# Look-ahead of the weight rounding and splitting on the Scalar and Vector engines, over the whole projection stream

A Trainium2 kernel in raw Bass, reviewed for correctness before it was run.

## The reference

~~~python
import jax, jax.numpy as jnp
from jax import lax
import numpy as np
D_MODEL = 2048
BATCH = 1
SEQ = 256
DEPTH = 1
MEM_LEN = 256
MLA_HEADS = 8
MLA_NOPE_DIM = 128
MLA_ROPE_DIM = 64
MLA_QK_DIM = MLA_NOPE_DIM + MLA_ROPE_DIM
MLA_V_DIM = 128
MLA_Q_RANK = 512
MLA_KV_RANK = 256
SB_HEADS = 8
SB_HEAD_DIM = 128
MLA_OUT = MLA_HEADS * MLA_V_DIM
SB_OUT = SB_HEADS * SB_HEAD_DIM
D_MIX = MLA_OUT + SB_OUT
IN_SPLITS = (MLA_Q_RANK,
             MLA_Q_RANK + MLA_KV_RANK,
             MLA_Q_RANK + MLA_KV_RANK + MLA_ROPE_DIM,
             MLA_Q_RANK + MLA_KV_RANK + MLA_ROPE_DIM + SB_OUT,
             MLA_Q_RANK + MLA_KV_RANK + MLA_ROPE_DIM + 2 * SB_OUT)
IN_COLS = MLA_Q_RANK + MLA_KV_RANK + MLA_ROPE_DIM + 3 * SB_OUT
MEM_HEADS = 4
MEM_HEAD_DIM = 128
N_GROUPS = 4
EXPERTS_PER_GROUP = 8
N_EXPERTS = N_GROUPS * EXPERTS_PER_GROUP
TOP_K = 2
D_EXPERT = 512
Q_BLOCK = 128
ROPE_THETA = 10000.0
EPS = 1e-6
kernel_name = "hymba_mla_stickbreaking_hiermoe_block"
def rms_norm(x, g):
    xf = x.astype(jnp.float32)
    y = xf * lax.rsqrt(jnp.mean(xf * xf, axis=-1, keepdims=True) + EPS)
    return (y * g.astype(jnp.float32)).astype(x.dtype)
def rotary_tables(positions):
    inv_freq = ROPE_THETA ** (-jnp.arange(0, MLA_ROPE_DIM, 2, dtype=jnp.float32) / MLA_ROPE_DIM)
    ang = positions.astype(jnp.float32)[..., None] * inv_freq
    return jnp.cos(ang), jnp.sin(ang)
def apply_rope(x, cos, sin):
    x1, x2 = jnp.split(x.astype(jnp.float32), 2, axis=-1)
    return jnp.concatenate([x1 * cos - x2 * sin, x2 * cos + x1 * sin], axis=-1).astype(x.dtype)
def to_blocks(t):
    b, s, h, d = t.shape
    return t.reshape(b, s // Q_BLOCK, Q_BLOCK, h, d).transpose(1, 0, 3, 2, 4)
def from_blocks(o):
    nb, b, h, blk, d = o.shape
    return o.transpose(1, 0, 3, 2, 4).reshape(b, nb * blk, h, d)
def mla_attention(q, k, v):
    s_len = q.shape[1]
    scale = MLA_QK_DIM ** -0.5
    k_pos = jnp.arange(s_len)
    def block(args):
        q_blk, bi = args
        s = jnp.einsum('bhqd,bkhd->bhqk', q_blk, k).astype(jnp.float32) * scale
        q_pos = bi * Q_BLOCK + jnp.arange(Q_BLOCK)
        mask = k_pos[None, :] <= q_pos[:, None]
        p = jax.nn.softmax(jnp.where(mask, s, -jnp.inf), axis=-1).astype(v.dtype)
        return jnp.einsum('bhqk,bkhd->bhqd', p, v)
    o = lax.map(block, (to_blocks(q), jnp.arange(s_len // Q_BLOCK)))
    return from_blocks(o)
def stick_breaking_attention(q, k, v):
    s_len = q.shape[1]
    scale = SB_HEAD_DIM ** -0.5
    k_pos = jnp.arange(s_len)
    def block(args):
        q_blk, bi = args
        z = jnp.einsum('bhqd,bkhd->bhqk', q_blk, k).astype(jnp.float32) * scale
        q_pos = bi * Q_BLOCK + jnp.arange(Q_BLOCK)
        mask = k_pos[None, :] < q_pos[:, None]
        log_beta = jax.nn.log_sigmoid(z)
        log_1m = jnp.where(mask, jax.nn.log_sigmoid(-z), 0.0)
        later = lax.cumsum(log_1m, axis=3, reverse=True) - log_1m
        a = jnp.where(mask, jnp.exp(log_beta + later), 0.0).astype(v.dtype)
        return jnp.einsum('bhqk,bkhd->bhqd', a, v)
    o = lax.map(block, (to_blocks(q), jnp.arange(s_len // Q_BLOCK)))
    return from_blocks(o)
def memory_cross_attention(h, mem_n, w_q, w_kv, w_o):
    b, s, _ = h.shape
    m = mem_n.shape[1]
    q = (h @ w_q).reshape(b, s, MEM_HEADS, MEM_HEAD_DIM)
    kv = (mem_n @ w_kv).reshape(b, m, 2, MEM_HEADS, MEM_HEAD_DIM)
    k, v = kv[:, :, 0], kv[:, :, 1]
    sc = jnp.einsum('bshd,bmhd->bhsm', q, k).astype(jnp.float32) * (MEM_HEAD_DIM ** -0.5)
    p = jax.nn.softmax(sc, axis=-1).astype(v.dtype)
    o = jnp.einsum('bhsm,bmhd->bshd', p, v).reshape(b, s, MEM_HEADS * MEM_HEAD_DIM)
    return o @ w_o
def hierarchical_moe(h, w_group, b_group, w_expert_router, b_expert, w_gate, w_up, w_down):
    b, s, d = h.shape
    t = h.reshape(b * s, d)
    group_prob = jax.nn.softmax((t @ w_group).astype(jnp.float32) + b_group.astype(jnp.float32), axis=-1)
    p_g, g_idx = lax.top_k(group_prob, 1)
    exp_logits = ((t @ w_expert_router).astype(jnp.float32) + b_expert.astype(jnp.float32)
                  ).reshape(-1, N_GROUPS, EXPERTS_PER_GROUP)
    sel_logits = jnp.einsum('tg,tge->te', jax.nn.one_hot(g_idx[:, 0], N_GROUPS, dtype=jnp.float32), exp_logits)
    p_e, e_idx = lax.top_k(jax.nn.softmax(sel_logits, axis=-1), TOP_K)
    p_e = p_e / jnp.sum(p_e, axis=-1, keepdims=True)
    gates = p_g * p_e
    expert_id = g_idx * EXPERTS_PER_GROUP + e_idx
    combine = jnp.einsum('tk,tke->te', gates,
                         jax.nn.one_hot(expert_id, N_EXPERTS, dtype=jnp.float32)).astype(h.dtype)
    a = jnp.einsum('td,edf->tef', t, w_gate)
    u = jnp.einsum('td,edf->tef', t, w_up)
    act = jax.nn.silu(a) * u * combine[:, :, None]
    y = jnp.einsum('tef,efd->td', act, w_down)
    return y.reshape(b, s, d)
def setup_inputs(seed: int = 0) -> dict:
    key = jax.random.key(seed)
    ks = jax.random.split(key, 26)
    f32 = jnp.float32
    L = DEPTH
    def w(k, shape, fan_in):
        return jax.random.normal(k, shape, f32) * (fan_in ** -0.5)
    def gain(k, shape):
        return 1.0 + 0.02 * jax.random.normal(k, shape, f32)
    return {
        "x": jax.random.normal(ks[0], (BATCH, SEQ, D_MODEL), f32),
        "mem": jax.random.normal(ks[1], (BATCH, MEM_LEN, D_MODEL), f32),
        "positions": jnp.broadcast_to(jnp.arange(SEQ, dtype=jnp.int32), (BATCH, SEQ)),
        "norm_mix": gain(ks[2], (L, D_MODEL)),
        "w_in": w(ks[3], (L, D_MODEL, IN_COLS), D_MODEL),
        "norm_q_lat": gain(ks[4], (L, MLA_Q_RANK)),
        "w_q_b": w(ks[5], (L, MLA_Q_RANK, MLA_HEADS * MLA_QK_DIM), MLA_Q_RANK),
        "norm_kv_lat": gain(ks[6], (L, MLA_KV_RANK)),
        "w_kv_b": w(ks[7], (L, MLA_KV_RANK, MLA_HEADS * (MLA_NOPE_DIM + MLA_V_DIM)), MLA_KV_RANK),
        "norm_mla_out": gain(ks[8], (L, MLA_OUT)),
        "norm_sb_out": gain(ks[9], (L, SB_OUT)),
        "w_out": w(ks[10], (L, D_MIX, D_MODEL), D_MIX),
        "norm_mem_x": gain(ks[11], (L, D_MODEL)),
        "norm_mem_src": gain(ks[12], (L, D_MODEL)),
        "w_mem_q": w(ks[13], (L, D_MODEL, MEM_HEADS * MEM_HEAD_DIM), D_MODEL),
        "w_mem_kv": w(ks[14], (L, D_MODEL, 2 * MEM_HEADS * MEM_HEAD_DIM), D_MODEL),
        "w_mem_o": w(ks[15], (L, MEM_HEADS * MEM_HEAD_DIM, D_MODEL), MEM_HEADS * MEM_HEAD_DIM),
        "norm_ffn": gain(ks[16], (L, D_MODEL)),
        "w_group": w(ks[17], (L, D_MODEL, N_GROUPS), D_MODEL),
        "b_group": 0.01 * jax.random.normal(ks[18], (L, N_GROUPS), f32),
        "w_expert_router": w(ks[19], (L, D_MODEL, N_EXPERTS), D_MODEL),
        "b_expert": 0.01 * jax.random.normal(ks[20], (L, N_EXPERTS), f32),
        "w_gate": w(ks[21], (L, N_EXPERTS, D_MODEL, D_EXPERT), D_MODEL),
        "w_up": w(ks[22], (L, N_EXPERTS, D_MODEL, D_EXPERT), D_MODEL),
        "w_down": w(ks[23], (L, N_EXPERTS, D_EXPERT, D_MODEL), D_EXPERT),
        "norm_final": gain(ks[24], (D_MODEL,)),
    }
def reference(x, mem, positions, norm_mix, w_in, norm_q_lat, w_q_b, norm_kv_lat, w_kv_b,
              norm_mla_out, norm_sb_out, w_out, norm_mem_x, norm_mem_src, w_mem_q, w_mem_kv,
              w_mem_o, norm_ffn, w_group, b_group, w_expert_router, b_expert, w_gate, w_up,
              w_down, norm_final):
    b, s, _ = x.shape
    cos, sin = rotary_tables(positions)
    for l in range(DEPTH):
        h = rms_norm(x, norm_mix[l])
        proj = h @ w_in[l]
        c_q, c_kv, k_pe, q_sb, k_sb, v_sb = jnp.split(proj, IN_SPLITS, axis=-1)
        q = (rms_norm(c_q, norm_q_lat[l]) @ w_q_b[l]).reshape(b, s, MLA_HEADS, MLA_QK_DIM)
        q_nope, q_pe = q[..., :MLA_NOPE_DIM], q[..., MLA_NOPE_DIM:]
        kv = (rms_norm(c_kv, norm_kv_lat[l]) @ w_kv_b[l]).reshape(b, s, MLA_HEADS, MLA_NOPE_DIM + MLA_V_DIM)
        k_nope, v_mla = kv[..., :MLA_NOPE_DIM], kv[..., MLA_NOPE_DIM:]
        q_pe = apply_rope(q_pe, cos[:, :, None, :], sin[:, :, None, :])
        k_pe = apply_rope(k_pe, cos, sin)
        q_mla = jnp.concatenate([q_nope, q_pe], axis=-1)
        k_mla = jnp.concatenate(
            [k_nope, jnp.broadcast_to(k_pe[:, :, None, :], (b, s, MLA_HEADS, MLA_ROPE_DIM))], axis=-1)
        o_mla = mla_attention(q_mla, k_mla, v_mla).reshape(b, s, MLA_OUT)
        o_sb = stick_breaking_attention(q_sb.reshape(b, s, SB_HEADS, SB_HEAD_DIM),
                                        k_sb.reshape(b, s, SB_HEADS, SB_HEAD_DIM),
                                        v_sb.reshape(b, s, SB_HEADS, SB_HEAD_DIM)).reshape(b, s, SB_OUT)
        mixed = jnp.concatenate([rms_norm(o_mla, norm_mla_out[l]), rms_norm(o_sb, norm_sb_out[l])], axis=-1)
        x = x + mixed @ w_out[l]
        mem_n = rms_norm(mem, norm_mem_src[l])
        x = x + memory_cross_attention(rms_norm(x, norm_mem_x[l]), mem_n, w_mem_q[l], w_mem_kv[l], w_mem_o[l])
        x = x + hierarchical_moe(rms_norm(x, norm_ffn[l]), w_group[l], b_group[l], w_expert_router[l],
                                 b_expert[l], w_gate[l], w_up[l], w_down[l])
    return rms_norm(x, norm_final)
_drawn_inputs = setup_inputs
def setup_inputs(seed=0):
    import zlib
    import numpy as np
    out = dict(_drawn_inputs(seed))
    spreads = {}
    factors = {'norm_q_lat': 3.866,
     'norm_kv_lat': 2.902,
     'norm_mla_out': 4.56,
     'norm_sb_out': 3.082,
     'norm_mem_x': 8.0,
     'norm_mem_src': 8.0,
     'norm_ffn': 2.733,
     'b_group': 4.755,
     'b_expert': 4.191,
     'norm_final': 2.841}
    for name, (base, spread) in spreads.items():
        noise = np.random.default_rng([zlib.crc32(name.encode()), seed]).standard_normal(out[name].shape)
        drawn = base * np.exp(spread * noise) if base else spread * noise
        out[name] = __import__('jax').numpy.asarray(drawn.astype(out[name].dtype))
    for name, factor in factors.items():
        out[name] = (out[name] * factor).astype(out[name].dtype)
    return out
~~~

## The kernel before

This version passed the check below.

Parts that the change does not touch are left out, as marked.

~~~python
from contextlib import ExitStack
import concourse.bass as bass
from concourse import mybir
F32 = mybir.dt.float32
F32R = mybir.dt.float32r
I32 = mybir.dt.int32
U32 = mybir.dt.uint32
ALU = mybir.AluOpType
ACT = mybir.ActivationFunctionType
AX = mybir.AxisListType.X
P = 128
SEQ, D = 256, 2048
TT = SEQ // P
KD = D // P
Q_RANK, KV_RANK, ROPE = 512, 256, 64
HEADS, HD = 8, 128
MEM_HEADS = 4
GROUPS, PER_GROUP = 4, 8
EXPERTS = GROUPS * PER_GROUP
FE = 512
SLOTS = 32
NJ = P // SLOTS
MAX_PASSES = SEQ // SLOTS
FIRST_PIECES = [(0, 2), (2, 4), (4, 8)]
AHEAD = 3
PASS_ROWS = EXPERTS * SLOTS
EPS = 1e-6
SC_MLA = float(HD + ROPE) ** -0.5
SC_SB = float(HD) ** -0.5
BLK = 3 * P
RING = 5
BY_GAIN = 3
X_PARTS = 4
EARLY_OUT = {5: 0, 6: 1, 7: 3}
LATE_OUT = {6: 2, 7: 4}
MIX_TURNS = [(2,), (3, 4), (5,), (6,), (7,), (), (), ()]
UK = 2
UN = 512
Q_LAT, KV_LAT, SB_Q, SB_K, SB_V, Q_PE, Q_NOPE, K_NOPE, V_MLA = 0, 1, 2, 4, 6, 8, 9, 11, 13
MEM_K, MEM_V, W_OUT, MEM_Q, MEM_O, CHUNKS = 15, 16, 17, 25, 26, 30
def chunk_tiles(c):
    if Q_PE <= c < K_NOPE:
        return Q_RANK // P
    if K_NOPE <= c < MEM_K:
        return KV_RANK // P
    if W_OUT <= c < MEM_Q:
        return HEADS
    return MEM_HEADS if c >= MEM_O else KD
def chunk_cols(c):
    return KV_RANK + ROPE if c == KV_LAT else UN
UNITS = []
# ... lines 52 to 56 left out
POS = {unit: n for n, unit in enumerate(UNITS)}
START = [POS[(c, 0)] for c in range(CHUNKS)]
DONE = [POS[(c, chunk_tiles(c) // UK - 1)] + 1 for c in range(CHUNKS)]
EARLY_AT = [START[W_OUT + 2] + 4 + 2 * n for n in range(12)] + [START[MEM_Q] + 5 + n for n in range(4)]
LATENT = [(c, i) for c in range(Q_PE, MEM_K) for i in range(chunk_tiles(c) // UK)]
MEM_UNITS = [(c, i) for c in (MEM_K, MEM_V) for i in range(KD // UK)]
OUT_PAIRS = [0, 1, 4, 2, 5, 6, 3, 7]
TURNED = [SB_Q, SB_Q + 1, SB_K, SB_K + 1, KV_LAT, Q_PE, Q_NOPE, Q_NOPE + 1, K_NOPE, K_NOPE + 1,
          MEM_K, MEM_Q]
BY_VECTOR = list(range(W_OUT, MEM_Q)) + list(range(MEM_O, CHUNKS))
SPLITS = [("mix", KD), ("q", 4), ("kv", 2), ("mem", KD), ("out", KD), ("memx", KD)]
# ... lines 68 to 72 left out
SPLIT_K = dict(SPLITS)
SPLIT_BANK = []
# ... lines 75 to 80 left out
def layer(nc, x, mem, positions, norm_mix, w_in, norm_q_lat, w_q_b, norm_kv_lat, w_kv_b,
# ... lines 82 to 86 left out
    def S(name):
        if name not in sems:
            sems[name] = ctx.enter_context(nc.semaphore(name))
        return sems[name]
    with ctx:
# ... lines 92 to 213 left out
        ps = [ctx.enter_context(nc.psum_tensor(f"ps{i}", [P, 512], F32)) for i in range(8)]
        def unit_src(c, i):
# ... lines 216 to 218 left out
            def headed(w, width, h0, nh, lo, hi):
                return w[0, rows, h0 * width:(h0 + nh) * width].rearrange(
                    "(k p) (h c) -> p k h c", p=P, c=width)[:, :, :, lo:hi]
            if MEM_K <= c <= MEM_V:
                return [cols(w_mem_kv, (c - MEM_K) * UN)]
            if c < Q_PE:
                n0 = {Q_LAT: 0, KV_LAT: Q_RANK}.get(c, Q_RANK + KV_RANK + ROPE + (c - SB_Q) * UN)
                return [cols(w_in, n0, chunk_cols(c))]
            if c == Q_PE:
# ... lines 228 to 232 left out
            if c < W_OUT:
                return [headed(w_kv_b, 2 * HD, 4 * (c - V_MLA), 4, HD, 2 * HD)]
            if c < MEM_Q:
                q, g = divmod(c - W_OUT, 2)
                rows = slice((g * HEADS + i * UK) * P, (g * HEADS + (i + 1) * UK) * P)
                return [w_out[0, rows, q * UN:(q + 1) * UN].rearrange("(k p) n -> p k n", p=P)]
            if c == MEM_Q:
                return [cols(w_mem_q, 0)]
            return [cols(w_mem_o, (c - MEM_O) * UN)]
# ... lines 242 to 245 left out
        def turned_dst(c):
            if c == MEM_K:
                return km_t[:, :, :]
            if c in (SB_Q, SB_Q + 1):
# ... lines 250 to 265 left out
        def turn_bank(m):
            return 4 + m % (2 if bank0[KV_LAT] <= m < bank0[MEM_K] else 4)
        def turn_free(m):
            if m < bank0[KV_LAT]:
                return m - 3
            return m - 1 if m < bank0[MEM_K] else bank0[MEM_K]
        def acc_bank(c):
            if c in (MEM_K, MEM_V):
                return 2
            return 2 * ((c - W_OUT) % 2) if c >= W_OUT else 2 * (c % 2)
        def bank_user(c):
            return {MEM_K: V_MLA, MEM_V: MEM_K, W_OUT: V_MLA + 1, W_OUT + 1: MEM_V}.get(c, c - 2)
        SS_MEM, SS_X, SS_Q, SS_KV, SS_A, SS_B, SS_X1, SS_X2, = range(0, 16, 2)
        block = ctx.enter_context(nc.Block())
        @block.sync
        def _(sp):
# ... lines 282 to 292 left out
            def early_piece(n):
# ... lines 294 to 302 left out
                else:
                    j, side = divmod(n - 8, 2)
                    if j == 2 and side == 0:
                        sp.wait_ge(S("w_used"), START[MEM_Q])
                    cols = slice(side * D // 2, (side + 1) * D // 2)
                    sp.dma_start((down0, down1)[j // 2][:, j % 2, cols],
# ... lines 309 to 349 left out
            def load_first(m):
                w = (w_gate, w_up)[m][0, 0].rearrange("(k p) f -> p k f", p=P)
                sp.dma_start(gu[0][:, 0, m], w[:, 0:KD // 2, :]).then_inc(S("gu_loaded00"), 16)
            sp.wait_ge(S("w_used"), START[MEM_O])
            load_first(1)
            def load_rows(b, m, q0, q1):
# ... lines 356 to 419 left out
        def _(pe):
# ... lines 421 to 445 left out
            def project_units(c, units, a0=0, hi=a_hi, lo=a_lo):
                kn, n = chunk_tiles(c), chunk_cols(c)
                acc = [ps[acc_bank(c) + t] for t in range(TT)]
                for i in units:
                    if i == 0 and c >= 2:
                        pe.wait_ge(*chunk_out(bank_user(c)))
                    u = POS[(c, i)]
                    pe.wait_ge(S("w_rounded"), u + 1)
                    pe.wait_ge(S("w_split"), u + 1)
# ... lines 455 to 494 left out
            for i in range(KD // UK):
                pe.wait_ge(S("split_lo"), 2 * i + 2)
                project_units(Q_LAT, [i])
                for kk in MIX_TURNS[i]:
                    split_turn("mix", x_res, 2 * kk, 2 * kk + 2)
# ... lines 500 to 589 left out
            pe.wait_ge(S("split_lo"), SPLIT0["mem"] + 2)
            project_units(MEM_K, [0])
            pe.wait_ge(S("turn_copied"), bank0[MEM_K])
            scores(0)
            pe.wait_ge(S("split_lo"), SPLIT0["mem"] + KD)
            project_units(MEM_K, [1])
            for h in range(HEADS):
                later(h)
# ... lines 598 to 623 left out
            project_out(W_OUT + 1, 3)
            turn(MEM_K)
            for q in range(1, D // UN):
                project(W_OUT + 2 * q)
                pe.wait_ge(*chunk_out(W_OUT + 2 * q - 1))
                pe.wait_ge(S("turn_copied"), bank0[MEM_K] + 2)
                split_turn("memx", x_res, 4 * (q - 1), 4 * q)
                project(W_OUT + 2 * q + 1, a0=HEADS)
            pe.wait_ge(S("split_lo"), SPLIT0["memx"] + KD - 4)
            project_units(MEM_Q, range(0, 3), 0, a2_hi, a2_lo)
            pe.wait_ge(*chunk_out(MEM_Q - 1))
            split_turn("memx", x_res, KD - 4, KD)
            project_units(MEM_Q, [3], 0, a2_hi, a2_lo)
            def project_tile(c, i, t, hi, lo):
                kn = chunk_tiles(c)
                u = POS[(c, i)]
                acc = ps[acc_bank(c) + t]
                pe.wait_ge(S("w_rounded"), u + 1)
# ... lines 642 to 658 left out
            def mem_scores(t):
                pe.wait_ge(S("turn_copied"), bank0[MEM_Q] + t + 1)
                for p in range(2):
                    for i in range(2):
# ... lines 663 to 690 left out
            for i in (4, 5):
                project_tile(MEM_Q, i, 0, a2_hi, a2_lo)
            pe.wait_ge(S("split_lo"), SPLIT0["memx"] + KD)
            project_tile(MEM_Q, 6, 0, a2_hi, a2_lo)
            project_tile(MEM_Q, 7, 0, a2_hi, a2_lo).then_inc(S("queries_made"), 1)
            project_tile(MEM_Q, 4, 1, a2_hi, a2_lo)
            turn_queries(0)
            project_tile(MEM_Q, 5, 1, a2_hi, a2_lo)
            mem_scores(0)
            project_tile(MEM_Q, 6, 1, a2_hi, a2_lo)
            project_tile(MEM_Q, 7, 1, a2_hi, a2_lo)
            mem_turn(0, 0)
            mem_turn(0, 1)
# ... lines 704 to 711 left out
            mem_values(1, 1)
            pe.wait_ge(*chunk_out(MEM_Q - 1))
            pe.wait_ge(S("memo_lo"), 1)
            project_tile(MEM_O, 0, 0, a_hi, memo_lo)
# ... lines 716 to 941 left out
        def _(sc):
            done = [0]
            def rounded(upto):
                for u in range(done[0], min(upto, len(UNITS))):
                    c, i = UNITS[u]
# ... lines 947 to 974 left out
            def out_head(n):
                p, b = OUT_PAIRS[n], SPLIT0["out"] // 2 + n
                sc.wait_ge(S("w_used"), POS[(MEM_V, p)] + 1)
                sc.wait_ge(S("split_turned"), b + 1)
                for i in range(2):
# ... lines 980 to 982 left out
            def chunk_copy(c, dst, col=None):
                sc.wait_ge(S("w_used"), DONE[c])
                for t in range(TT):
                    ins = sc.activation(dst(t), ps[acc_bank(c) + t][:, 0:chunk_cols(c)], ACT.Copy,
# ... lines 987 to 1005 left out
            sc.activation(g_t[:, 0:16], ps[2][:, 0:16], ACT.Copy).then_inc(S("gains_copied"), 1)
            sc.wait_ge(S("gains_copied"), 1)
            for kk in range(KD // 2):
                split_head("mix", 0, k_from=2 * kk, k_to=2 * kk + 2)
                rounded(kk + 1)
            sc.wait_ge(S("gains_turned"), 2)
            sc.activation(g_t[:, 16:86], ps[3][:, 16:86], ACT.Copy).then_inc(S("gains_copied"), 1)
            sc.wait_ge(S("gains_copied"), 2)
            junk = v_mla[:, :, :].rearrange("p t d -> p (t d)")
            for t in range(TT):
                rounded(START[KV_LAT] + 2 * t + 2)
                square(x_res[:, t], sums[:, SS_X + t:SS_X + t + 1], junk)
                sq[0] += 1
                sc.wait_ge(S("squared"), sq[0])
            rounded(DONE[Q_LAT] + RING)
            sc.wait_ge(S("rstd"), 1)
            for c in range(Q_LAT, Q_PE):
                rounded(DONE[c] + RING)
                if c == Q_LAT:
                    chunk_copy(c, lambda t: c_q[:, t, :], SS_X)
                    rounded(DONE[Q_LAT] + RING + 2)
                    sc.wait_ge(*chunk_out(c))
                    squares_of(c_q, SS_Q, junk[:, 0:Q_RANK])
                elif c == KV_LAT:
                    chunk_copy(c, lambda t: c_kv[:, t, :], SS_X)
                    sc.wait_ge(*chunk_out(c))
                    squares_of(c_kv[:, :, 0:KV_RANK], SS_KV, junk[:, 0:KV_RANK])
                    sc.dma_start(mem_sb[:, :, :], mem[0].rearrange("(t p) d -> p t d", p=P)).then_inc(
                        S("mem_loaded"), 16)
                elif c < SB_V:
                    to_nat(c, SS_X)
                    if c == SB_Q:
                        sc.wait_ge(S("angles"), 1)
                        sc.activation(rope_cs[:, :, :, :], rope_cs[:, :, :, :], ACT.Sin).then_inc(
                            S("rope_ready"), 1)
                        sc.preload_act_table_set("natural_log_exp_and_others")
                else:
                    n0 = (c - SB_V) * UN
                    chunk_copy(c, lambda t: v_sb[:, t, n0:n0 + UN], SS_X)
                if c == SB_K:
                    split_head("q", 48, hi=cq_hi)
                if c == SB_K + 1:
                    split_head("kv", 52, hi=ckv_hi)
            sc.wait_ge(S("rstd"), 3)
            for n, (c, i) in enumerate(LATENT):
                rounded(POS[(c, i)] + RING)
                if n < KD // 2:
                    split_head("mem", 16, START[Q_PE], k_from=2 * n, k_to=2 * n + 2)
                if POS[(c, i)] + 1 < DONE[c]:
                    continue
                if c < V_MLA:
                    to_nat(c, SS_Q if c < K_NOPE else SS_KV)
                else:
                    t = c - V_MLA
                    chunk_copy(c, lambda s: v_mla[:, s, t * UN:(t + 1) * UN], SS_KV)
                    square(mem_sb[:, t], sums[:, SS_MEM + t:SS_MEM + t + 1], mem_junk[:, :])
                    sq[0] += 1
                    sc.wait_ge(S("squared"), sq[0])
            def head_norm(h):
                sc.wait_ge(S("o_copied"), h + 1)
                for t in range(TT):
                    for g in range(2):
                        d = (g * HEADS + h) * HD
                        if steps[0]:
                            sc.wait_ge(S("head_squared"), steps[0])
                        sc.activation(head_junk[:, :], o_cat[:, t, d:d + HD], ACT.Square,
                                      accum_out=head_ss[:, t, g, h:h + 1]).then_inc(
                                          S("head_squared"), 1)
                        steps[0] += 1
            steps = [0]
            for i in range(HEADS + 1):
                if i < HEADS:
                    rounded(START[MEM_K] + 2 * i + RING)
                if i >= 1:
                    h = i - 1
                    sc.wait_ge(S("probs_turned"), h + 1)
                    if h >= 1:
                        sc.wait_ge(S("o_made"), h)
                    sc.activation(pt_mla[:, :], ps[4][:, 0:BLK], ACT.Copy).then_inc(
                        S("probs_copied"), 1)
                    sc.wait_ge(S("sb_summed"), h + 1)
                    sc.activation(sb_b[:, h % 2], sb_b[:, h % 2], ACT.Exp).then_inc(S("sb_exp"), 1)
                if i == HEADS:
                    rounded(START[MEM_K] + 2 * i + RING)
                if i in EARLY_OUT:
                    out_head(EARLY_OUT[i])
                if i < HEADS:
                    h = i
                    sc.wait_ge(S("sb_scored"), h + 1)
                    sc.activation(sb_e[:, :], ps[1][:, 0:BLK], ACT.Abs).then_inc(S("sb_abs"), 1)
                    sc.wait_ge(S("sb_abs"), h + 1)
                    sc.activation(sb_e[:, :], sb_e[:, :], ACT.Exp, scale=-SC_SB).then_inc(
                        S("sb_expabs"), 1)
                    sc.wait_ge(S("sb_expabs"), h + 1)
                    if h >= 1:
                        sc.wait_ge(S("sb_logs"), h)
                    sc.activation(sb_l[:, :], sb_e[:, :], ACT.Ln, bias=1.0).then_inc(
                        S("sb_log1p"), 1)
                    sc.wait_ge(S("mla_max"), h + 1)
                    for t, cols in enumerate((slice(0, P), slice(P, BLK))):
                        ins = sc.activation(p_mla[:, h % 2, cols], p_mla[:, h % 2, cols], ACT.Exp,
                                            bias=row_n[:, h, t:t + 1],
                                            accum_out=row_s[:, h, t:t + 1])
                    ins.then_inc(S("mla_probs"), 1)
                if i == 3:
                    sc.wait_ge(S("rstd"), 4)
                    to_nat(MEM_K, SS_MEM)
                if i in LATE_OUT:
                    out_head(LATE_OUT[i])
                if i == HEADS - 1:
                    chunk_copy(MEM_V, lambda t: v_mem[:, t, :], SS_MEM)
                if 2 <= i < HEADS:
                    head_norm(i - 2)
            out_head(5)
            rounded(POS[(W_OUT, 1)] + RING)
            head_norm(HEADS - 2)
            rounded(POS[(W_OUT, 2)] + RING)
            head_norm(HEADS - 1)
            rounded(POS[(W_OUT + 1, 0)] + RING)
            out_head(6)
            out_head(7)
            def memx_heads(q):
                split_head("memx", 32, hi=a2_hi, k_from=4 * q, k_to=4 * q + 4)
                x_squares(q, junk1)
            for c in range(W_OUT, MEM_Q):
                rounded(DONE[c] + RING)
                if c > W_OUT and (c - W_OUT) % 2 == 0:
                    memx_heads((c - W_OUT) // 2 - 1)
            rounded(START[MEM_Q] + 3 + RING)
            memx_heads(3)
            rounded(DONE[MEM_Q])
            sc.wait_ge(S("rstd"), 6)
            sc.wait_ge(S("queries_made"), 1)
            sc.activation(nat[:, 1, 0, :], ps[acc_bank(MEM_Q)][:, :], ACT.Copy,
                          scale=rstd[:, SS_X1:SS_X1 + 1]).then_inc(S("queries_copied0"), 1)
            def mem_exp(t, p):
                n = 2 * t + p
                sc.wait_ge(S("mem_max"), n + 1)
                if n >= 2:
                    sc.wait_ge(S("mem_pturned"), n - 1)
                for i in range(2):
                    h = 2 * p + i
                    ins = sc.activation(pm[:, p, i, :], ps[2 - 2 * t + p][:, i * SEQ:(i + 1) * SEQ],
# ... lines 1149 to 1158 left out
            def memo_high(t):
                sc.wait_ge(S("memo_turned"), t + 1)
                sc.activation(a_hi[:, 0:MEM_HEADS, t * P:(t + 1) * P],
                              ps[5 + t][:, :].rearrange("p (h t) -> p h t", h=MEM_HEADS),
                              ACT.Copy).then_inc(S("memo_hi"), 1)
            rounded(POS[(MEM_O, 0)] + 1)
            mem_exp(0, 0)
            mem_exp(0, 1)
            mem_pt(0, 0)
            mem_pt(0, 1)
            rounded(POS[(MEM_O, 0)] + 3)
            mem_exp(1, 0)
            mem_exp(1, 1)
            memo_high(0)
            mem_pt(1, 0)
            mem_pt(1, 1)
            rounded(POS[(MEM_O, 0)] + 4)
            memo_high(1)
            for q in range(1, 4):
                rounded(DONE[MEM_O + q - 1] + RING)
                sc.wait_ge(*chunk_out(MEM_O + q - 1))
                x_squares(q - 1, junk2)
            sc.wait_ge(S("h_turned"), 6)
            sc.wait_ge(S("logits"), 1)
            for i in (2, 3):
                sc.activation(h_t[:, 0, i, :], ps[5][:, i % 2 * SEQ:(i % 2 + 1) * SEQ], ACT.Copy,
                              scale=g_t[:, 78 + i:79 + i]).then_inc(S("h_copied"), 1)
            sc.wait_ge(S("tile_added"), 1)
            x_squares(3, junk2, (0,))
            sc.wait_ge(*chunk_out(CHUNKS - 1))
            x_squares(3, junk2, (1,))
            for t in range(TT):
                sc.wait_ge(S("logits"), 4 + t)
                sc.activation(parts[:, t * P:(t + 1) * P], ps[6 + t][:, 0:P], ACT.Copy).then_inc(
# ... lines 1193 to 1265 left out
        def _(ve):
            done = [0]
            steps = [0]
            def link(ins):
                steps[0] += 1
                ins.then_inc(S("vector_step"), 1)
                ve.wait_ge(S("vector_step"), steps[0])
            def split_w(upto):
                for u in range(done[0], min(upto, len(UNITS))):
                    n = chunk_cols(UNITS[u][0])
# ... lines 1276 to 1318 left out
                    b = rt_a[:, 1, 0:n].rearrange("p (h c) -> p h c", h=heads)
                    d = rt_a[:, 2, 0:n].rearrange("p (h c) -> p h c", h=heads)
                    e = rt_a[:, 3, 0:n].rearrange("p (h c) -> p h c", h=heads)
                    ve.tensor_tensor(a, x1(t), cb, ALU.mult)
                    ve.tensor_tensor(b, x2(t), sb, ALU.mult)
                    ve.tensor_tensor(d, x2(t), cb, ALU.mult)
                    link(ve.tensor_tensor(e, x1(t), sb, ALU.mult))
                    ve.tensor_tensor(dst1(t), a, b, ALU.subtract)
                    link(ve.tensor_tensor(dst2(t), d, e, ALU.add))
            rt_a = place("rope_tmp", [P, 4, 256], offset=e_at + 80 * 1024)
            ve.wait_ge(S("gains_copied"), 1)
            for kk in range(KD // 2):
                split_rest("mix", 0, k_from=2 * kk, k_to=2 * kk + 2)
                split_w(kk + 1)
            split_w(DONE[Q_LAT] + RING)
            from math import pi
            import numpy as np
            half = ROPE // 2
            inv = small[:, 0:half]
            pf = small[:, 32:34]
            ve.wait_ge(S("inv_freq"), 1)
            ve.wait_ge(S("pos_loaded"), 16 * TT)
            link(ve.tensor_copy(pf, pos_i[:, :]))
            turns = place("rope_turns", [P, TT, ROPE // 2], offset=e_at + 84 * 1024)
            for t in range(TT):
                ins = ve.tensor_scalar(rope_cs[:, 1, t, :], inv, pf[:, t:t + 1], None, ALU.mult)
            link(ins)
            magic = 1.5 * 2.0 ** 23
            c1 = 6.28125
            c2 = float(np.float32(2 * pi - c1))
            c3 = 2 * pi - c1 - c2
            ang, cosv = rope_cs[:, 1], rope_cs[:, 0]
            link(ve.tensor_scalar(turns[:, :, :], ang, 1.0 / (2 * pi), magic, ALU.mult, ALU.add))
            link(ve.tensor_scalar(turns[:, :, :], turns[:, :, :], -magic, None, ALU.add))
            for cc in (c1, c2, c3):
                link(ve.scalar_tensor_tensor(out=ang, in0=turns[:, :, :], scalar=-cc, in1=ang,
                                             op0=ALU.mult, op1=ALU.add))
            link(ve.tensor_scalar(cosv, ang, pi / 2, None, ALU.add))
            link(ve.tensor_scalar(turns[:, :, :], cosv, pi, -2 * pi, ALU.is_gt, ALU.mult))
            link(ve.tensor_tensor(cosv, cosv, turns[:, :, :], ALU.add))
            ve.tensor_scalar(rope_cs[:, :, :, :], rope_cs[:, :, :, :], 3.1415925, -3.1415925, ALU.min,
                             ALU.max).then_inc(S("angles"), 1)
            for c in range(Q_LAT, Q_PE):
                split_w(DONE[c] + RING)
                if c == SB_K + 1:
                    split_rest("kv", 52, hi=ckv_hi, lo=ckv_lo)
                if SB_Q <= c - 1 < SB_V:
                    copy_turned(c - 1)
                    if c == SB_K:
                        split_rest("q", 48, hi=cq_hi, lo=cq_lo)
                    if c - 1 == SB_K + 1:
                        j = TURNED.index(KV_LAT)
                        ve.wait_ge(S("rope_ready"), 1)
                        ve.wait_ge(S("turned"), bank0[SB_K + 1])
                        ve.wait_ge(*chunk_out(KV_LAT))
                        kn = nat[:, j % 2]
                        rope(lambda t: kn[:, t:t + 1, 0:half], lambda t: kn[:, t:t + 1, half:ROPE],
                             lambda t: c_kv[:, t:t + 1, KV_RANK:KV_RANK + half],
                             lambda t: c_kv[:, t:t + 1, KV_RANK + half:KV_RANK + ROPE], 1)
                        ve.tensor_copy(kn[:, :, ROPE:2 * ROPE], kn[:, :, 0:ROPE]).then_inc(
                            S("roped"), 1)
            copy_turned(KV_LAT)
            for n, (c, i) in enumerate(LATENT):
                split_w(POS[(c, i)] + RING)
                if n < KD // 2:
                    split_rest("mem", 16, k_from=2 * n, k_to=2 * n + 2)
                if (c, i) == (Q_PE, 1):
                    j = TURNED.index(Q_PE)
                    ve.wait_ge(*chunk_out(Q_PE))
                    qn = nat[:, j % 2].rearrange("p t (h c) -> p t h c", c=ROPE)
                    rope(lambda t: qn[:, t, :, 0:half], lambda t: qn[:, t, :, half:ROPE],
                         lambda t: qn[:, t, :, 0:half], lambda t: qn[:, t, :, half:ROPE], HEADS)
                    ve.tensor_copy(small[:, 62:63], small[:, 33:34]).then_inc(S("roped"), 1)
                if c == Q_NOPE + 1:
                    copy_turned((Q_PE, Q_NOPE)[i])
                if K_NOPE <= c <= V_MLA:
                    copy_turned(c - 1)
            ve.wait_ge(S("w_used"), START[MEM_K])
            for i in range(HEADS + 1):
                if i < HEADS:
                    split_w(START[MEM_K] + 2 * i + RING)
                if i >= 1:
                    h = i - 1
                    ve.wait_ge(S("sb_later"), h + 1)
                    ve.tensor_tensor(sb_b[:, h % 2], ps[5][:, 0:BLK], sb_b[:, h % 2],
                                     ALU.add).then_inc(S("sb_summed"), 1)
                if i == HEADS:
                    split_w(START[MEM_K] + 2 * i + RING)
                if i in EARLY_OUT:
                    out_rest(EARLY_OUT[i])
                if i < HEADS:
                    h = i
                    ve.wait_ge(S("sb_abs"), h + 1)
                    link(ve.tensor_scalar(sb_b[:, h % 2], ps[1][:, 0:BLK], SC_SB, 0.0, ALU.mult,
                                          ALU.min))
                    ve.wait_ge(S("sb_log1p"), h + 1)
                    link(ve.tensor_tensor(sb_b[:, h % 2], sb_b[:, h % 2], sb_l[:, :],
                                          ALU.subtract))
                    if h >= 1:
                        ve.wait_ge(S("sb_later"), h)
                    ve.scalar_tensor_tensor(out=sb_m[:, :], in0=ps[1][:, 0:BLK],
                                            scalar=-SC_SB, in1=sb_b[:, h % 2], op0=ALU.mult,
                                            op1=ALU.add).then_inc(S("sb_logs"), 1)
                    ve.wait_ge(S("mla_scored"), h + 1)
                    if h >= 2:
                        ve.wait_ge(S("probs_turned"), h - 1)
                    ve.scalar_tensor_tensor(out=p_mla[:, h % 2], in0=ps[0][:, 0:BLK], scalar=SC_MLA,
                                            in1=mla_mask[:, :], op0=ALU.mult, op1=ALU.add).then_inc(
                                                S("mla_masked"), 1)
                    ve.wait_ge(S("mla_masked"), h + 1)
                    ve.tensor_reduce(row_m[:, h, 0:1], p_mla[:, h % 2, 0:P], AX, ALU.max)
                    link(ve.tensor_reduce(row_m[:, h, 1:2], p_mla[:, h % 2, P:BLK], AX, ALU.max))
                    ve.tensor_scalar(row_n[:, h, :], row_m[:, h, :], -1.0, None, ALU.mult).then_inc(
                        S("mla_max"), 1)
                if i in LATE_OUT:
                    out_rest(LATE_OUT[i])
                if i == HEADS:
                    out_rest(5)
                    split_w(POS[(W_OUT, 1)] + RING)
                if i >= 1:
                    h = i - 1
                    ve.wait_ge(S("o_made"), h + 1)
                    link(ve.reciprocal(row_r[:, h, :], row_s[:, h, :]))
                    o = ps[6]
                    for t in range(TT):
                        ve.tensor_scalar(o_cat[:, t, h * HD:(h + 1) * HD], o[:, t * P:(t + 1) * P],
                                         row_r[:, h, t:t + 1], None, ALU.mult)
                    ve.tensor_copy(o_cat[:, :, (HEADS + h) * HD:(HEADS + h + 1) * HD],
                                   o[:, 2 * P:4 * P].rearrange("p (t d) -> p t d", t=TT)).then_inc(
                                       S("o_copied"), 1)
            split_w(POS[(W_OUT + 1, 0)] + RING)
            out_rest(6)
            out_rest(7)
            ve.wait_ge(S("head_squared"), 4 * HEADS)
            for g, col in enumerate((SS_A, SS_B)):
                ins = ve.tensor_reduce(sums[:, col:col + TT].rearrange("p (t a) -> p t a", a=1),
                                       head_ss[:, :, g, :], AX, ALU.add)
            ins.then_inc(S("sums_made"), 1)
            def add_chunk(c, n0):
                ve.wait_ge(S("w_used"), DONE[c])
                for t in range(TT):
                    xs = x_res[:, t, n0:n0 + UN]
                    ins = ve.tensor_tensor(xs, ps[acc_bank(c) + t][:, :], xs, ALU.add)
                ins.then_inc(S("chunk_added"), 1)
            def add_heads(c):
                q, g = divmod(c - W_OUT, 2)
                col = (SS_A, SS_B)[g]
                ve.wait_ge(S("w_used"), DONE[c])
                for t in range(TT):
                    xs = x_res[:, t, q * UN:(q + 1) * UN]
# ... lines 1469 to 1474 left out
                        ins.then_inc(S("half_added"), 1)
                if g == 0:
                    ve.wait_ge(S("half_added"), 2 * q + 2)
                    ve.sem_inc(S("chunk_added"), 1)
                else:
                    ins.then_inc(S("chunk_added"), 1)
            def x_sums(col, squares_):
                ve.wait_ge(S("x_squared"), squares_)
                ve.tensor_reduce(sums[:, col:col + TT].rearrange("p (t a) -> p t a", a=1),
                                 chunk_ss[:, :, :], AX, ALU.add).then_inc(S("sums_made"), 1)
            def memx_rests(q):
                split_rest("memx", 32, hi=a2_hi, lo=a2_lo, k_from=4 * q, k_to=4 * q + 4)
            ve.wait_ge(S("rstd"), 5)
            for c in range(W_OUT, MEM_Q):
                split_w(DONE[c] + RING - (1 if c == W_OUT else 0))
                add_heads(c)
                if c == W_OUT + 1:
                    copy_turned(MEM_K)
                if c > W_OUT and (c - W_OUT) % 2 == 0:
                    memx_rests((c - W_OUT) // 2 - 1)
            split_w(START[MEM_Q] + 3 + RING)
            memx_rests(3)
            x_sums(SS_X1, 4 * TT)
            split_w(DONE[MEM_Q])
            def queries_turned(t):
                m = bank0[MEM_Q] + t
                ve.wait_ge(S("turned"), m + 1)
                ve.tensor_copy(qm_t[:, 0:MEM_HEADS, t * P:(t + 1) * P],
                               ps[5 + t][:, :].rearrange("p (h t) -> p h t", h=MEM_HEADS)).then_inc(
                                   S("turn_copied"), 1)
            def mem_max(t, p):
                ve.wait_ge(S("mem_scored"), 2 * t + p + 1)
                heads = slice(2 * p, 2 * p + 2)
                link(ve.tensor_reduce(mrow[:, 0, heads, t:t + 1],
                                      ps[2 - 2 * t + p][:, :].rearrange("p (i m) -> p i m", i=2), AX, ALU.max))
# ... lines 1510 to 1528 left out
            mem_max(0, 1)
            split_w(POS[(MEM_O, 0)] + 1)
            ve.wait_ge(S("w_used"), START[MEM_O])
            ve.tensor_scalar(nat[:, 1, 1, :], ps[acc_bank(MEM_Q) + 1][:, :],
                             rstd[:, SS_X1 + 1:SS_X1 + 2], None, ALU.mult).then_inc(
                                 S("queries_copied1"), 1)
# ... lines 1535 to 1537 left out
            mem_norm(0)
            split_w(POS[(MEM_O, 0)] + 2)
            memo_low(0)
            split_w(POS[(MEM_O, 0)] + 3)
            mem_norm(1)
            split_w(POS[(MEM_O, 0)] + 4)
            memo_low(1)
            def router_copy(q):
                for i in range(2 if q == 2 else 4):
                    ve.wait_ge(S("h_turned"), 2 * q + i // 2 + 1)
                    if q >= 2:
                        ve.wait_ge(S("logits"), q - 1)
                    ve.tensor_scalar(h_t[:, q % 2, i, :],
                                     ps[4 + i // 2][:, i % 2 * SEQ:(i % 2 + 1) * SEQ],
                                     g_t[:, 70 + 4 * q + i:71 + 4 * q + i], None,
                                     ALU.mult).then_inc(S("h_copied"), 1)
            def add_tile(c, t):
                xs = x_res[:, t, (c - MEM_O) * UN:(c - MEM_O + 1) * UN]
                return ve.tensor_tensor(xs, ps[acc_bank(c) + t][:, :], xs, ALU.add)
            for q in range(2):
                ve.wait_ge(S("tile_made"), q + 1)
                add_tile(MEM_O + q, 0)
            for q in range(2):
                if q == 0:
                    split_w(DONE[MEM_O] + RING - 1)
                ve.wait_ge(S("w_used"), DONE[MEM_O + q])
                add_tile(MEM_O + q, 1).then_inc(S("chunk_added"), 1)
                if q == 0:
                    split_w(DONE[MEM_O] + RING)
                    router_copy(0)
            split_w(DONE[MEM_O + 1] + RING)
            router_copy(1)
            add_chunk(MEM_O + 2, 2 * UN)
            def last_copy(t):
                ve.wait_ge(S("last_turned"), t + 1)
                ve.wait_ge(S("logits"), 2)
                ve.tensor_tensor(h_t[:, 1, :, t * P:(t + 1) * P],
                                 ps[4 + t][:, :].rearrange("p (i t) -> p i t", i=4),
                                 g_t[:, 82:86].rearrange("p (i a) -> p i a", a=1).to_broadcast([P, 4, P]),
                                 ALU.mult).then_inc(S("last_copied"), 1)
            ve.tensor_tensor(both[:, :], ident[:, 0:36], ident[:, 64:100], ALU.add).then_inc(
                S("both_made"), 1)
            router_copy(2)
            ve.wait_ge(S("tile_made"), 3)
            add_tile(MEM_O + 3, 0).then_inc(S("tile_added"), 1)
            last_copy(0)
            ve.wait_ge(S("w_used"), DONE[MEM_O + 3])
            add_tile(MEM_O + 3, 1).then_inc(S("chunk_added"), 1)
            last_copy(1)
# ... lines 1587 to 1814 left out
        def _(gp):
# ... lines 1816 to 1867 left out
            norms([SS_X1], D, "sums_made", 2)
            gp.wait_ge(S("turned"), bank0[MEM_Q] + 2)
            gp.memset(w_r[:, :, 36:64], 0.0).then_inc(S("router_consts"), 1)
            gp.dma_start(w_r[:, :, EXPERTS:36], w_group[0].rearrange("(k p) g -> p k g", p=P)).then_inc(
# ... lines 1872 to 1901 left out
_INS = ["x", "mem", "positions", "norm_mix", "w_in", "norm_q_lat", "w_q_b", "norm_kv_lat", "w_kv_b",
# ... lines 1903 to 1905 left out
def kernel(**inputs):
# ... lines 1907 to 1912 left out
    for name in _INS:
        a = _np.ascontiguousarray(inputs[name])
        arrays[f"in_{name}"] = a
        args.append(nc.dram_tensor(f"in_{name}", a.shape, _mybir.dt.from_np(a.dtype),
                                   kind="ExternalInput").ap())
    args.append(nc.dram_tensor("out_0", (1, SEQ, D), F32, kind="ExternalOutput").ap())
# ... lines 1919 to 1922 left out
~~~

## The change

Weights stream through a five-slot ring. ScalarE rounds each unit to its high part, VectorE makes the low part, and TensorE consumes both. The change separates how far ahead of TensorE the two engines prepare units (`LEAD = 3`) from the ring's depth (`RING = 5`). They should then stop waiting for a slot to drain before turning to copies, splits and softmax work. Slot reuse still follows `RING`; only the targets passed to `rounded(...)` and `split_w(...)` move.

~~~diff
--- before.py
+++ after.py
@@ -28,8 +28,9 @@
 SC_MLA = float(HD + ROPE) ** -0.5
 SC_SB = float(HD) ** -0.5
 BLK = 3 * P
 RING = 5
+LEAD = 3
 BY_GAIN = 3
 X_PARTS = 4
 EARLY_OUT = {5: 0, 6: 1, 7: 3}
 LATE_OUT = {6: 2, 7: 4}
@@ -1016,15 +1017,15 @@
                 rounded(START[KV_LAT] + 2 * t + 2)
                 square(x_res[:, t], sums[:, SS_X + t:SS_X + t + 1], junk)
                 sq[0] += 1
                 sc.wait_ge(S("squared"), sq[0])
-            rounded(DONE[Q_LAT] + RING)
+            rounded(DONE[Q_LAT] + LEAD)
             sc.wait_ge(S("rstd"), 1)
             for c in range(Q_LAT, Q_PE):
-                rounded(DONE[c] + RING)
+                rounded(DONE[c] + LEAD)
                 if c == Q_LAT:
                     chunk_copy(c, lambda t: c_q[:, t, :], SS_X)
-                    rounded(DONE[Q_LAT] + RING + 2)
+                    rounded(DONE[Q_LAT] + LEAD + 2)
                     sc.wait_ge(*chunk_out(c))
                     squares_of(c_q, SS_Q, junk[:, 0:Q_RANK])
                 elif c == KV_LAT:
                     chunk_copy(c, lambda t: c_kv[:, t, :], SS_X)
@@ -1047,9 +1048,9 @@
                 if c == SB_K + 1:
                     split_head("kv", 52, hi=ckv_hi)
             sc.wait_ge(S("rstd"), 3)
             for n, (c, i) in enumerate(LATENT):
-                rounded(POS[(c, i)] + RING)
+                rounded(POS[(c, i)] + LEAD)
                 if n < KD // 2:
                     split_head("mem", 16, START[Q_PE], k_from=2 * n, k_to=2 * n + 2)
                 if POS[(c, i)] + 1 < DONE[c]:
                     continue
@@ -1074,9 +1075,9 @@
                         steps[0] += 1
             steps = [0]
             for i in range(HEADS + 1):
                 if i < HEADS:
-                    rounded(START[MEM_K] + 2 * i + RING)
+                    rounded(START[MEM_K] + 2 * i + LEAD)
                 if i >= 1:
                     h = i - 1
                     sc.wait_ge(S("probs_turned"), h + 1)
                     if h >= 1:
@@ -1085,9 +1086,9 @@
                         S("probs_copied"), 1)
                     sc.wait_ge(S("sb_summed"), h + 1)
                     sc.activation(sb_b[:, h % 2], sb_b[:, h % 2], ACT.Exp).then_inc(S("sb_exp"), 1)
                 if i == HEADS:
-                    rounded(START[MEM_K] + 2 * i + RING)
+                    rounded(START[MEM_K] + 2 * i + LEAD)
                 if i in EARLY_OUT:
                     out_head(EARLY_OUT[i])
                 if i < HEADS:
                     h = i
@@ -1116,23 +1117,23 @@
                     chunk_copy(MEM_V, lambda t: v_mem[:, t, :], SS_MEM)
                 if 2 <= i < HEADS:
                     head_norm(i - 2)
             out_head(5)
-            rounded(POS[(W_OUT, 1)] + RING)
+            rounded(POS[(W_OUT, 1)] + LEAD)
             head_norm(HEADS - 2)
-            rounded(POS[(W_OUT, 2)] + RING)
+            rounded(POS[(W_OUT, 2)] + LEAD)
             head_norm(HEADS - 1)
-            rounded(POS[(W_OUT + 1, 0)] + RING)
+            rounded(POS[(W_OUT + 1, 0)] + LEAD)
             out_head(6)
             out_head(7)
             def memx_heads(q):
                 split_head("memx", 32, hi=a2_hi, k_from=4 * q, k_to=4 * q + 4)
                 x_squares(q, junk1)
             for c in range(W_OUT, MEM_Q):
-                rounded(DONE[c] + RING)
+                rounded(DONE[c] + LEAD)
                 if c > W_OUT and (c - W_OUT) % 2 == 0:
                     memx_heads((c - W_OUT) // 2 - 1)
-            rounded(START[MEM_Q] + 3 + RING)
+            rounded(START[MEM_Q] + 3 + LEAD)
             memx_heads(3)
             rounded(DONE[MEM_Q])
             sc.wait_ge(S("rstd"), 6)
             sc.wait_ge(S("queries_made"), 1)
@@ -1174,9 +1175,9 @@
             mem_pt(1, 1)
             rounded(POS[(MEM_O, 0)] + 4)
             memo_high(1)
             for q in range(1, 4):
-                rounded(DONE[MEM_O + q - 1] + RING)
+                rounded(DONE[MEM_O + q - 1] + LEAD)
                 sc.wait_ge(*chunk_out(MEM_O + q - 1))
                 x_squares(q - 1, junk2)
             sc.wait_ge(S("h_turned"), 6)
             sc.wait_ge(S("logits"), 1)
@@ -1329,9 +1330,9 @@
             ve.wait_ge(S("gains_copied"), 1)
             for kk in range(KD // 2):
                 split_rest("mix", 0, k_from=2 * kk, k_to=2 * kk + 2)
                 split_w(kk + 1)
-            split_w(DONE[Q_LAT] + RING)
+            split_w(DONE[Q_LAT] + LEAD)
             from math import pi
             import numpy as np
             half = ROPE // 2
             inv = small[:, 0:half]
@@ -1358,9 +1359,9 @@
             link(ve.tensor_tensor(cosv, cosv, turns[:, :, :], ALU.add))
             ve.tensor_scalar(rope_cs[:, :, :, :], rope_cs[:, :, :, :], 3.1415925, -3.1415925, ALU.min,
                              ALU.max).then_inc(S("angles"), 1)
             for c in range(Q_LAT, Q_PE):
-                split_w(DONE[c] + RING)
+                split_w(DONE[c] + LEAD)
                 if c == SB_K + 1:
                     split_rest("kv", 52, hi=ckv_hi, lo=ckv_lo)
                 if SB_Q <= c - 1 < SB_V:
                     copy_turned(c - 1)
@@ -1378,9 +1379,9 @@
                         ve.tensor_copy(kn[:, :, ROPE:2 * ROPE], kn[:, :, 0:ROPE]).then_inc(
                             S("roped"), 1)
             copy_turned(KV_LAT)
             for n, (c, i) in enumerate(LATENT):
-                split_w(POS[(c, i)] + RING)
+                split_w(POS[(c, i)] + LEAD)
                 if n < KD // 2:
                     split_rest("mem", 16, k_from=2 * n, k_to=2 * n + 2)
                 if (c, i) == (Q_PE, 1):
                     j = TURNED.index(Q_PE)
@@ -1395,16 +1396,16 @@
                     copy_turned(c - 1)
             ve.wait_ge(S("w_used"), START[MEM_K])
             for i in range(HEADS + 1):
                 if i < HEADS:
-                    split_w(START[MEM_K] + 2 * i + RING)
+                    split_w(START[MEM_K] + 2 * i + LEAD)
                 if i >= 1:
                     h = i - 1
                     ve.wait_ge(S("sb_later"), h + 1)
                     ve.tensor_tensor(sb_b[:, h % 2], ps[5][:, 0:BLK], sb_b[:, h % 2],
                                      ALU.add).then_inc(S("sb_summed"), 1)
                 if i == HEADS:
-                    split_w(START[MEM_K] + 2 * i + RING)
+                    split_w(START[MEM_K] + 2 * i + LEAD)
                 if i in EARLY_OUT:
                     out_rest(EARLY_OUT[i])
                 if i < HEADS:
                     h = i
@@ -1433,9 +1434,9 @@
                 if i in LATE_OUT:
                     out_rest(LATE_OUT[i])
                 if i == HEADS:
                     out_rest(5)
-                    split_w(POS[(W_OUT, 1)] + RING)
+                    split_w(POS[(W_OUT, 1)] + LEAD)
                 if i >= 1:
                     h = i - 1
                     ve.wait_ge(S("o_made"), h + 1)
                     link(ve.reciprocal(row_r[:, h, :], row_s[:, h, :]))
@@ -1445,9 +1446,9 @@
                                          row_r[:, h, t:t + 1], None, ALU.mult)
                     ve.tensor_copy(o_cat[:, :, (HEADS + h) * HD:(HEADS + h + 1) * HD],
                                    o[:, 2 * P:4 * P].rearrange("p (t d) -> p t d", t=TT)).then_inc(
                                        S("o_copied"), 1)
-            split_w(POS[(W_OUT + 1, 0)] + RING)
+            split_w(POS[(W_OUT + 1, 0)] + LEAD)
             out_rest(6)
             out_rest(7)
             ve.wait_ge(S("head_squared"), 4 * HEADS)
             for g, col in enumerate((SS_A, SS_B)):
@@ -1485,15 +1486,15 @@
             def memx_rests(q):
                 split_rest("memx", 32, hi=a2_hi, lo=a2_lo, k_from=4 * q, k_to=4 * q + 4)
             ve.wait_ge(S("rstd"), 5)
             for c in range(W_OUT, MEM_Q):
-                split_w(DONE[c] + RING - (1 if c == W_OUT else 0))
+                split_w(DONE[c] + LEAD - (1 if c == W_OUT else 0))
                 add_heads(c)
                 if c == W_OUT + 1:
                     copy_turned(MEM_K)
                 if c > W_OUT and (c - W_OUT) % 2 == 0:
                     memx_rests((c - W_OUT) // 2 - 1)
-            split_w(START[MEM_Q] + 3 + RING)
+            split_w(START[MEM_Q] + 3 + LEAD)
             memx_rests(3)
             x_sums(SS_X1, 4 * TT)
             split_w(DONE[MEM_Q])
             def queries_turned(t):
@@ -1558,15 +1559,15 @@
                 ve.wait_ge(S("tile_made"), q + 1)
                 add_tile(MEM_O + q, 0)
             for q in range(2):
                 if q == 0:
-                    split_w(DONE[MEM_O] + RING - 1)
+                    split_w(DONE[MEM_O] + LEAD - 1)
                 ve.wait_ge(S("w_used"), DONE[MEM_O + q])
                 add_tile(MEM_O + q, 1).then_inc(S("chunk_added"), 1)
                 if q == 0:
-                    split_w(DONE[MEM_O] + RING)
+                    split_w(DONE[MEM_O] + LEAD)
                     router_copy(0)
-            split_w(DONE[MEM_O + 1] + RING)
+            split_w(DONE[MEM_O + 1] + LEAD)
             router_copy(1)
             add_chunk(MEM_O + 2, 2 * UN)
             def last_copy(t):
                 ve.wait_ge(S("last_turned"), t + 1)
~~~

## The check

The check is the build for the chip, then a run in the instruction-level simulator with its race detector on. The run must end, and the outputs must be finite and agree with the reference within bounds. The ways it can end:

A. it passes
B. a data race: two accesses to the same memory (SBUF, PSUM or DRAM) that nothing orders, a PSUM bank conflict among them
C. a semaphore race: a wait that different increments can meet, or an increment or clear that is not ordered with a wait and can change what the wait sees
D. deadlock or hang: instructions wait on each other for ever, whether the build finds the cycle, the simulator stops, or the run times out
E. NaN or inf turns up in an output or on the way
F. wrong values: finite, but they differ from the reference by more than the check allows
G. a read of memory that was never written or still holds another tile's data, or an access out of bounds
H. the build refuses the kernel: no space, an operand or instruction that the hardware rules do not allow, or a check of the builder such as low-precision accumulation
I. the chip stops the program with an error

## The review, before the run

**What orders the stream.** TensorE takes unit u only after `pe.wait_ge(S("w_rounded"), u + 1)` and `pe.wait_ge(S("w_split"), u + 1)`. Both producers are cumulative. `for u in range(done[0], min(upto, len(UNITS)))` does exactly the units below the highest target ever passed. A smaller target is harmless only if two things hold: no wait between targets needs a later unit, and some final target reaches `len(UNITS)`.

**Unit numbers.** Chunks 0–7 have 8 units each (0–63). The latent chunks have 3·2 + 4·1 = 10 (64–73). MEM_K and MEM_V have 16 (74–89). W_OUT has 8·4 = 32 (90–121), MEM_Q has 8 (122–129), and MEM_O has 4·2 = 8 (130–137). The total is 138. The list construction is not shown, but the last chunks are naturally in order, so `DONE[MEM_O]` = 132, `DONE[MEM_O + 1]` = 134 and `DONE[MEM_O + 2]` = 136.

**Slot reuse.** Preparing fewer units ahead cannot overwrite a slot sooner. The ring depth itself is unchanged.

**Projections up to Q_PE.** `chunk_copy` waits for `w_used >= DONE[c]`, and units through `DONE[c] + 2` are ready by then. Safe for the chunk copies; the order of some turns is not shown.

**Head loop.** Trip i prepares up to 74 + 2i + 3. At i = 7 that is 91, and `chunk_copy(MEM_V, ...)` needs 90. The tightest `out_head` wait, LATE_OUT at i = 6, needs `POS[(MEM_V, 4)] + 1` = 87, and that trip prepares up to 89. Safe.

**Tail of the heads.** VectorE has 94 units split before waiting for `o_made` 8 if the units are in plain order. Whether TensorE turns output pairs 6 and 7 before needing a later unit lies in omitted lines, so some doubt remains.

**W_OUT and MEM_Q.** `split_turn("memx", ...)` for quarter q-1 follows `project(W_OUT + 2 * q)`, whose units are covered. The last quarter is turned after unit 124, and the targets are 125, then 128. Units 128 and 129 come from the unchanged `rounded(DONE[MEM_Q])` and `split_w(DONE[MEM_Q])`. Safe.

**MEM_O on ScalarE.** The targets are 134, then 132+3 = 135, 134+3 = 137 and 136+3 = 139, clipped to 138. Every unit is rounded.

**MEM_O on VectorE, the least trusted place.** The targets are 134 (from `split_w(POS[(MEM_O, 0)] + 4)`), then 132+2 = 134, 132+3 = 135, and finally `split_w(DONE[MEM_O + 1] + LEAD)` = 137. That last call used to be 134+5 = 139, clipped to 138, so it finished the stream. Now units 0–136 are split and unit 137, `(MEM_O + 3, 1)`, is not.

No later call repairs this before VectorE blocks. The visible code after it runs `router_copy(1)`, `add_chunk(MEM_O + 2, 2 * UN)`, `router_copy(2)`, then `ve.wait_ge(S("tile_made"), 3)`. That third tile is tile 0 of MEM_O + 3, which accumulates units 136 and 137. TensorE needs `w_split` at 138 for it, and the count stays at 137. VectorE cannot get past its own wait, or an earlier one behind the same stall, to any omitted code. `add_tile(MEM_O + 3, ...)`, `last_copy` and all the expert work never happen. ScalarE also stops at `tile_added` or before. This is the unsatisfiable set of semaphore waits that the Trainium skill's "Debugging Trainium Hangs" lists as a cause of kernel hangs.

**Races.** A `RING` target also used to imply `w_used >= DONE[c]`. The readers of finished banks wait for themselves, among them `chunk_copy`, `add_heads` and `add_chunk`; `out_head` has its own `w_used` wait too, and so has VectorE before the head loop (`wait_ge(S("w_used"), START[MEM_K])`). A scratch overlay that leaned on the old implicit wait is possible but not visible.

**Numerics, shapes, dtypes, space.** No operand, buffer or instruction form changes, so wrong values or a refused operand would need another cause.

Chances: A 4%, B 4%, C 1%, D 88%, E 0.5%, F 1%, G 1%, H 0.3%, I 0.2%.

Forecast: D.

## The result

The version deadlocked.

~~~text
DeadlockException: Deadlock detected!
simulate(): machine quiescent with 43 timeline(s) still parked — deadlock:
  core 0 I-3348: parked on DeviceAcquire { device: Engine { engine: PE, component: WAIT_STAGE }, role: OTHER, parts: DeviceParts { mask: 65535, mode: 0 } }
  core 0 I-3348: parked on SemWait { wait: SyncWait { sync_type: semaphore, id: 140, ant_name: Some("w_split"), wait_mode: sem_ge_imm, wait_value: Some(138), wait_reg: None }, receive_overhead_ns: 29 }
  core 0 I-3349: parked on DeviceAcquire { device: Engine { engine: PE, component: WAIT_STAGE }, role: OTHER, parts: DeviceParts { mask: 65535, mode: 0 } }
  core 0 I-3350: parked on DeviceAcquire { device: Engine { engine: PE, component: WAIT_STAGE }, role: OTHER, parts: DeviceParts { mask: 65535, mode: 0 } }
  core 0 I-3351: parked on DeviceAcquire { device: Engine { engine: PE, component: WAIT_STAGE }, role: OTHER, parts: DeviceParts { mask: 65535, mode: 0 } }
  core 0 I-3352: parked on DeviceAcquire { device: Engine { engine: PE, component: WAIT_STAGE }, role: OTHER, parts: DeviceParts { mask: 65535, mode: 0 } }
  core 0 I-3353: parked on DeviceAcquire { device: Engine { engine: PE, component: WAIT_STAGE }, role: OTHER, parts: DeviceParts { mask: 65535, mode: 0 } }
  core 0 I-3355: parked on DeviceAcquire { device: Engine { engine: PE, component: WAIT_STAGE }, role: OTHER, parts: DeviceParts { mask: 65535, mode: 0 } }
  core 0 I-3356: parked on DeviceAcquire { device: Engine { engine: PE, component: WAIT_STAGE }, role: OTHER, parts: DeviceParts { mask: 65535, mode: 0 } }
  core 0 I-3360: parked on DeviceAcquire { device: Engine { engine: PE, component: ISSUE_QUEUE }, role: OTHER, parts: DeviceParts { mask: 65535, mode: 0 } }
  core 0 I-475: parked on SemWait { wait: SyncWait { sync_type: semaphore, id: 112, ant_name: Some("w_used"), wait_mode: sem_ge_imm, wait_value: Some(138), wait_reg: None }, receive_overhead_ns: 0 }
  core 0 I-4928: parked on SemWait { wait: SyncWait { sync_type: semaphore, id: 177, ant_name: Some("tile_added"), wait_mode: sem_ge_imm, wait_value: Some(1), wait_reg: None }, receive_overhead_ns: 4 }
  core 0 I-5869: parked on SemWait { wait: SyncWait { sync_type: semaphore, id: 171, ant_name: Some("tile_made"), wait_mode: sem_ge_imm, wait_value: Some(3), wait_reg: None }, receive_overhead_ns: 7 }
  core 0 I-5871: parked on DeviceAcquire { device: Eng
~~~

## The repair

A later version passed the same check. Against the failing version:

~~~diff
--- before.py
+++ after.py
@@ -1170,19 +1170,19 @@
             rounded(POS[(MEM_O, 0)] + 3)
             mem_exp(1, 0)
             mem_exp(1, 1)
             memo_high(0)
             mem_pt(1, 0)
             mem_pt(1, 1)
             rounded(POS[(MEM_O, 0)] + 4)
             memo_high(1)
             for q in range(1, 4):
-                rounded(DONE[MEM_O + q - 1] + LEAD)
+                rounded(DONE[MEM_O + q - 1] + LEAD + 1)
                 sc.wait_ge(*chunk_out(MEM_O + q - 1))
                 x_squares(q - 1, junk2)
             sc.wait_ge(S("h_turned"), 6)
             sc.wait_ge(S("logits"), 1)
             for i in (2, 3):
                 sc.activation(h_t[:, 0, i, :], ps[5][:, i % 2 * SEQ:(i % 2 + 1) * SEQ], ACT.Copy,
                               scale=g_t[:, 78 + i:79 + i]).then_inc(S("h_copied"), 1)
             sc.wait_ge(S("tile_added"), 1)
             x_squares(3, junk2, (0,))
@@ -1560,19 +1560,19 @@
                 add_tile(MEM_O + q, 0)
             for q in range(2):
                 if q == 0:
                     split_w(DONE[MEM_O] + LEAD - 1)
                 ve.wait_ge(S("w_used"), DONE[MEM_O + q])
                 add_tile(MEM_O + q, 1).then_inc(S("chunk_added"), 1)
                 if q == 0:
                     split_w(DONE[MEM_O] + LEAD)
                     router_copy(0)
-            split_w(DONE[MEM_O + 1] + LEAD)
+            split_w(len(UNITS))
             router_copy(1)
             add_chunk(MEM_O + 2, 2 * UN)
             def last_copy(t):
                 ve.wait_ge(S("last_turned"), t + 1)
                 ve.wait_ge(S("logits"), 2)
                 ve.tensor_tensor(h_t[:, 1, :, t * P:(t + 1) * P],
                                  ps[4 + t][:, :].rearrange("p (i t) -> p i t", i=4),
                                  g_t[:, 82:86].rearrange("p (i a) -> p i a", a=1).to_broadcast([P, 4, P]),
                                  ALU.mult).then_inc(S("last_copied"), 1)
~~~

## Which parts matter

Each of these was run through the same check:

- only the part of the repair at lines 1179 to 1179 (from `rounded(DONE[MEM_O + q - 1] + LEAD)`) of the failing version: deadlocked, as before
- only the part of the repair at lines 1569 to 1569 (from `split_w(DONE[MEM_O + 1] + LEAD)`) of the failing version: passed the check

## Why

**Cause.** The fault is `split_w(DONE[MEM_O + 1] + LEAD)`, the last visible call that raises VectorE's target in the weight stream. The stream has 138 units, numbered 0 to 137. MEM_O fills the last eight: chunk MEM_O is units 130–131, and so on up to MEM_O + 3, which is units 136–137.

`DONE[MEM_O + 1]` is 134, and two more chunks of two units follow it, so the call must reach four units past that point. With `RING` it asked for 139, which `min(upto, len(UNITS))` clipped to 138. With `LEAD` it asks for 137, so unit 137 is left unsplit.

**Order of events.**
- VectorE issues the split of unit 136, then runs `router_copy(1)`, `add_chunk(MEM_O + 2, 2 * UN)` and `router_copy(2)`. It stops at `ve.wait_ge(S("tile_made"), 3)`, which stands after the short `split_w` in its code. This matches I-5869, parked on `tile_made` with value 3.
- TensorE reaches the last unit of MEM_O + 3. The use of unit u needs `w_split` at u + 1, so unit 137 needs 138. I-3348 is a PE instruction parked on exactly that value. The line that signals the third `tile_made` is not printed, but VectorE follows that wait with `add_tile(MEM_O + 3, 0)`; the tile accumulates units 136 and 137, so the signal must come after this wait is met.
- So TensorE waits for a split that VectorE has not issued, and VectorE waits for a tile that TensorE cannot finish. VectorE is in order, so no later code of its own could help.
- ScalarE's `sc.wait_ge(S("tile_added"), 1)` depends on `add_tile(MEM_O + 3, 0)`, which stands after VectorE's blocked wait. I-4928 matches it. I-475 waits for `w_used` at 138, which also needs unit 137 to be consumed.

**The repair.** `split_w(len(UNITS))` replaces the short target with the end of the stream. This part alone passed the check. It is a cure and not a silencing: unit 137 is actually split, TensorE's wait can be met, and the output values were compared with the reference. It also restores the target that the earlier version reached by clipping.

`rounded(DONE[MEM_O + q - 1] + LEAD + 1)` alone deadlocked as before, and the `split_w` line passed without it, so it has no part in the cure. ScalarE's loop goes on to q = 3, where the unrepaired target was 136 + 3 = 139, clipped to 138, so every unit was already rounded. The extra 1 only moves some rounding earlier.

The other replacements of `RING` by `LEAD` are harmless to this check, because the version repaired only at the `split_w` line keeps them all and passes.

**Not settled.** The message is cut off, and it does not name the engine of I-475 or what it goes on to do. Whether I-3348 comes from `project_tile` or another helper rests on omitted lines. A target of `DONE[MEM_O + 1] + LEAD + 1`, which is also 138, would supply the same unit; not run. No timing of the two settings is shown.

## On a chip

It would very likely hang on a chip too: the wait for `w_split` at 138 has no increment left to meet it, whatever the timing. This rests on the code and on the Trainium skill's "Debugging Trainium Hangs", which lists unsatisfiable semaphore waits as a cause of hangs; no chip run is shown.

## The review in hindsight

The review was right, and the run confirms the numbers its forecast rests on. The deciding step was to list VectorE's targets in MEM_O one by one: "134 (from `split_w(POS[(MEM_O, 0)] + 4)`), then 132+2 = 134, 132+3 = 135, and finally `split_w(DONE[MEM_O + 1] + LEAD)` = 137". Comparing the last with 138 showed that the old call had finished the stream by overshooting it and being clipped, and that the new call falls one unit short.

It then checked code order instead of assuming that a later call would catch up. It found `ve.wait_ge(S("tile_made"), 3)` after the short call, needing unit 137. The tool shows waits parked on the values it gave, `w_split` 138 and `tile_made` 3, and on `tile_added`, where it had said ScalarE would stop at the latest. Its separate count for ScalarE, which ends at 139 and is clipped to 138, explains why the `rounded` part of the repair alone did not end the deadlock. The doubt it left at the tail of the heads is closed by the run with only the `split_w` line repaired, which passed.

## What to carry to other kernels

When a look-ahead constant is reduced, list the cumulative targets of each producer engine to the end of the stream and check that the last one reaches the total, and that no wait the engine makes before a target depends on a unit which that target is the first to cover. A call that used to overshoot and be clipped by `min(upto, len(UNITS))` may have been the one that finished the job. Do this per engine: here the same substitution was harmless on ScalarE, whose loop ran a trip further, and fatal on VectorE. State the final target as the length of the stream, so that it does not depend on the look-ahead, and check that the slot waits this call makes do not depend on work the same engine does after it.
